# A change to a kernel

A Trainium2 kernel in Tile. Each change is traced through the code before it is run; then its result is given, and at the end why.

## The inputs

From the reference program:

~~~python
D_MODEL = 1024
BATCH = 1
SEQ = 256
DEPTH = 2
CTX_LEN = 256
GRID_W = 64
HEAD_DIM = 64
ROPE_BASE = 10000.0
N_MOD = 9
FFN_DIM = 2816
A_HEADS = 4
A_VDIM = 2 * HEAD_DIM
B_HEADS = 4
B_KDIM = 64
B_VDIM = 128
GATE_RANK = 16
GATE_TAU = 16.0
GLA_CHUNK = 64
C_HEADS = 8
C_KV_HEADS = 2
WINDOW = 128
Q_BLOCK = 128
KEY_SPAN = Q_BLOCK + 2 * WINDOW
NEG_INF = -1e30
MIX_SIZES = (A_HEADS * 2 * HEAD_DIM, A_HEADS * 2 * HEAD_DIM, A_HEADS * A_VDIM,
             B_HEADS * B_KDIM, B_HEADS * B_KDIM, B_HEADS * B_VDIM, 2 * GATE_RANK, B_HEADS * B_VDIM,
             C_HEADS * HEAD_DIM, C_KV_HEADS * HEAD_DIM, C_KV_HEADS * HEAD_DIM, 3 * D_MODEL)
IN_COLS = sum(MIX_SIZES)
SPLITS = tuple(int(s) for s in np.cumsum(MIX_SIZES)[:-1])
kernel_name = 'hybrid_prefix_dit_block'
_first_inputs = setup_inputs
_narrow_inputs = setup_inputs
~~~

The reference program's inputs, by name, type and shape:

~~~text
x: float32 [1, 256, 1024]
c: float32 [1, 1024]
ctx: float32 [1, 256, 1024]
c_ctx: float32 [1024]
w_ada: float32 [2, 1024, 9216]
b_ada: float32 [2, 9216]
norm_g: float32 [2, 3, 1024]
w_ffn1_in: float32 [2, 1024, 5632]
w_ffn1_out: float32 [2, 2816, 1024]
w_ffn2_in: float32 [2, 1024, 5632]
w_ffn2_out: float32 [2, 2816, 1024]
w_mix_in: float32 [2, 1024, 6944]
diff_lambda: float32 [2, 4, 64]
diff_subln: float32 [2, 128]
gla_gate_w: float32 [2, 2, 16, 256]
gla_gate_b: float32 [2, 2, 256]
gla_norm: float32 [2, 128]
swa_sink: float32 [2, 8]
w_br_a: float32 [2, 512, 1024]
w_br_b: float32 [2, 512, 1024]
w_br_c: float32 [2, 512, 1024]
w_mix_out: float32 [2, 1024, 1024]
final_g: float32 [1024]
~~~

## The kernel

This version passes the check below. Parts that the changes do not touch are left out, as marked.

~~~python
import math
from collections import deque
from contextlib import ExitStack
import concourse.bass as bass
import concourse.tile as tile
from concourse import mybir
from concourse._compat import with_exitstack
F32 = mybir.dt.float32
F32R = mybir.dt.float32r
U32 = mybir.dt.uint32
ACTF = mybir.ActivationFunctionType
ALU = mybir.AluOpType
AX = mybir.AxisListType
D = 1024
KD = 8
T = 256
FFN = 2816
KF = FFN // 128
DEPTH = 2
EPS = 1e-6
AQ, AK, AV = 0, 512, 1024
BQ, BK, BV, GLOW, RR = 1536, 1792, 2048, 2560, 2592
CQ, CK = 3104, 3616
GATES = 3872
C_COS, C_SIN, C_TRI, C_WIN, C_ID = 0, 256, 512, 1024, 1280
C_COLS = 1408
N_STAGE, N_SPLIT = 6, 4
N_SLOT = 69
# ... lines 29 to 34 left out
class Ring:
    def __init__(self, pool, n, prefix):
        self.pool, self.prefix, self.count = pool, prefix, 0
        self.free = deque(f"{prefix}{i}" for i in range(n))
        self.n = n
        self.low = n
        self.held = {}
    def get(self, dtype=F32, shape=(128, 512)):
        assert self.free, f"{self.prefix}: none left"
        tag = self.free.popleft()
        self.low = min(self.low, len(self.free))
        self.count += 1
        t = self.pool.tile(list(shape), dtype, name=f"{self.prefix}_t{self.count}", tag=tag, bufs=1)
        self.held[id(t)] = (t, tag)
        return t
    def put(self, *tiles):
        for t in tiles:
            self.free.append(self.held.pop(id(t))[1])
class Unit:
    def __init__(self, src, shape, parts, split=True):
        self.src, self.shape, self.parts, self.split = src, shape, parts, split
        self.raw = self.hi = self.lo = None
        self.turned = 0
        self.far = False
class Halves:
    def __init__(self, views):
        self.views = views
    def __getitem__(self, at):
        p, k, c = at
        return self.views[k // 2][p, k % 2, c]
def f32(ap):
    return ap.bitcast(F32)
@with_exitstack
def trunk_kernel(ctx: ExitStack, tc: tile.TileContext, a: dict, out: bass.AP, dbg=None):
    nc = tc.nc
    const = ctx.enter_context(tc.tile_pool(name="const", bufs=1))
    wp = ctx.enter_context(tc.tile_pool(name="w", bufs=1))
    sp = ctx.enter_context(tc.tile_pool(name="s", bufs=1))
    small = ctx.enter_context(tc.tile_pool(name="small", bufs=4))
    pp = ctx.enter_context(tc.tile_pool(name="pp", bufs=1, space=bass.MemoryType.PSUM))
    dram = ctx.enter_context(tc.tile_pool(name="dram", bufs=1, space=bass.MemoryType.DRAM))
    ctx.enter_context(tc.manual_schedule())
    S = Ring(sp, N_SLOT, "s")
    P = Ring(pp, 8, "p")
    def mm(o, l, r, start=True, stop=True):
        nc.tensor.matmul(o, l, r, start=start, stop=stop)
    def mm3(o, lh, ll, rh, rl, start, stop):
        mm(o, lh, rh, start, False)
        mm(o, lh, rl, False, False)
        mm(o, ll, rh, False, stop)
    def act(o, i, f, **kw):
        nc.scalar.activation(out=o, in_=i, func=f, **kw)
    def tt(o, x, y, op):
        nc.vector.tensor_tensor(out=o, in0=x, in1=y, op=op)
    def stt(o, x, s, y, op0, op1):
        nc.vector.scalar_tensor_tensor(out=o, in0=x, scalar=s, in1=y, op0=op0, op1=op1)
    def split(src, hi, lo):
        act(hi, src, ACTF.Copy)
        tt(lo, src, f32(hi), ALU.subtract)
    def col(v, name):
        t = const.tile([128, 1], F32, name=name)
        nc.vector.memset(t, v)
        return t
    kf = const.tile([128, C_COLS], F32, name="kf")
# ... lines 99 to 105 left out
    ones_d = const.tile([128, 128], F32, name="ones_d")
    nc.vector.memset(ones_d, 1.0 / D)
    sc = const.tile([128, KD, 32], F32, name="sc")
    nc.vector.memset(sc, 0.0)
    pick = const.tile([128, 2, 32], F32, name="pick")
# ... lines 111 to 113 left out
    cols = [const.tile([128, 108], F32, name=f"cols{l}") for l in range(DEPTH)]
    mods = [const.tile([128, 9, KD, 2], F32, name=f"mods{l}") for l in range(DEPTH)]
    sink = const.tile([128, DEPTH, 8], F32, name="sink")
    lamb = const.tile([128, DEPTH], F32, name="lamb")
    NG, BADA, SUB, GN, FG = 0, 24, 96, 97, 98
    xt = [None] * KD
    hh = [None] * KD
    hl = [None] * KD
    raw = {}
    n_part = 0
    def first_loads():
        cr = raw["c"] = S.get()
        nc.sync.dma_start(out=cr[0:8, 0:128], in_=a["c"].rearrange("o (k p) -> (o k) p", p=128))
        nc.scalar.dma_start(out=cr[8:16, 0:128], in_=a["c_ctx"].rearrange("(k p) -> k p", p=128))
        nc.scalar.dma_start(out=kf[:, C_ID:C_ID + 128], in_=a["k_f"][:, C_ID:C_ID + 128])
        for l in range(DEPTH):
            r = raw["rows", l] = S.get()
            nc.gpsimd.dma_start(out=r[24:96, 0:128], in_=a["b_ada"][l].rearrange("(k p) -> k p", p=128))
            nc.gpsimd.dma_start(out=r[0:24, 0:128], in_=a["norm_g"][l].rearrange("n (k p) -> (n k) p", p=128))
            nc.gpsimd.dma_start(out=r[96:97, 0:128], in_=a["diff_subln"][l:l + 1, :])
            nc.gpsimd.dma_start(out=r[97:98, 0:128], in_=a["gla_norm"][l:l + 1, :])
            nc.gpsimd.dma_start(out=r[98:106, 0:128], in_=a["final_g"].rearrange("(k p) -> k p", p=128))
    def token_loads():
        for half in range(2):
            for t in range(4):
                r = raw["t", half, t] = S.get()
                src = a["x"] if t < 2 else a["ctx"]
                nc.sync.dma_start(out=r, in_=src[0, (t % 2) * 128:(t % 2 + 1) * 128, half * 512:(half + 1) * 512])
    def opening():
        cr = raw.pop("c")
        ps = P.get()
        nc.tensor.transpose(ps[:, 0:16], cr[0:16, 0:128], ident[0:16, 0:16])
        act(sc[:, :, 0:1], ps[:, 0:8].rearrange("p (k o) -> p k o", o=1), ACTF.Silu)
        act(sc[:, :, 1:2], ps[:, 8:16].rearrange("p (k o) -> p k o", o=1), ACTF.Silu)
        P.put(ps)
        S.put(cr)
        exp_ln_tables()
    def params(l):
        r = raw.pop(("rows", l))
        ps = P.get()
        nc.tensor.transpose(ps[:, 0:106], r[0:106, 0:128], ident[0:106, 0:106])
        nc.vector.tensor_copy(out=cols[l][:, 0:106], in_=ps[:, 0:106])
        P.put(ps)
        S.put(r)
    def tokens(k):
        half, j = divmod(k, 4)
        ps = P.get()
        for t in range(4):
            nc.tensor.transpose(ps[:, t * 128:(t + 1) * 128], raw["t", half, t][:, j * 128:(j + 1) * 128], ident)
        xt[k] = S.get()
        if k % 2:
            nc.vector.tensor_copy(out=xt[k], in_=ps)
        else:
            act(xt[k], ps, ACTF.Copy)
        square(k, slice(0, 2 * T), ps)
        P.put(ps)
        if j == 3:
            S.put(*[raw.pop(("t", half, t)) for t in range(4)])
    def side_loads():
        nc.sync.dma_start(out=kf[:, 0:C_ID], in_=a["k_f"][:, 0:C_ID])
        for l in range(DEPTH):
            nc.sync.dma_start(out=sink[:, l, :], in_=a["swa_sink"][l:l + 1, :].to_broadcast([128, 8]))
            lp = S.get()
            nc.sync.dma_start(
                out=lp[:, 0:256],
                in_=a["diff_lambda"][l].rearrange("(o i) d -> o (i d)", o=1).to_broadcast([128, 256]),
            )
            v = lp[:, 0:256].rearrange("p (i m d) -> p i m d", i=2, m=2)
            pr = lp[:, 256:384].rearrange("p (i d) -> p i d", i=2)
            tt(pr, v[:, :, 0, :], v[:, :, 1, :], ALU.mult)
            s = small.tile([128, 2], F32, name="lam_s")
            nc.vector.tensor_reduce(out=s, in_=pr, axis=AX.X, op=ALU.add)
            e = small.tile([128, 2], F32, name="lam_e")
            act(e, s, ACTF.Exp)
            lam_init = 0.8 - 0.6 * math.exp(-0.3 * l)
            stt(lamb[:, l:l + 1], e[:, 1:2], lam_init, e[:, 0:1], ALU.subtract, ALU.subtract)
            S.put(lp)
    ada_ps = {}
    def ada_product(l, i, k, w, b0=0, nb=KD):
        if k == 0:
            ada_ps[l, i] = P.get()
        ps = ada_ps[l, i]
# ... lines 196 to 202 left out
        if k == KD - 1:
            ada_done(l, i, ada_ps.pop((l, i)), b0, nb)
    def ada_done(l, i, ps, b0=0, nb=KD, streams_=2):
        tr = S.get()
        nc.vector.transpose(out=tr[:, 0:32 * nb], in_=ps[:, 0:32 * nb])
        P.put(ps)
        m = mods[l][:, i, b0:b0 + nb, 0:streams_]
        def wide(c0):
            c = cols[l][:, c0 + b0:c0 + b0 + nb]
            return c.rearrange("p (b o) -> p b o", o=1).to_broadcast([128, nb, streams_])
        tt(m, tr[:, 0:32 * nb].rearrange("p (b r) -> p b r", r=32)[:, :, 0:streams_], wide(BADA + 8 * i), ALU.add)
        S.put(tr)
        if i % 3 == 1:
            stt(m, m, 1.0, wide(NG + 8 * (i // 3)), ALU.add, ALU.mult)
        elif i in (2, 8):
            nc.vector.tensor_scalar_mul(out=m, in0=m, scalar1=0.5)
    ada_acc = {}
    def ada_step(l, i, k, w):
        ns = 1 if l == DEPTH - 1 and i >= 5 else 2
        if k == 0:
            ada_acc[l, i] = [[S.get(), S.get()] for _ in range(ns)]
        acc = ada_acc[l, i]
        for s in range(ns):
            eng = nc.vector
            for hf in range(2):
                o, x, c = acc[s][hf], w[:, 512 * hf:512 * hf + 512], sc[:, k, s:s + 1]
                if k == 0:
                    eng.tensor_scalar_mul(out=o, in0=x, scalar1=c)
                else:
                    eng.scalar_tensor_tensor(out=o, in0=x, scalar=c, in1=o, op0=ALU.mult, op1=ALU.add)
        if k == KD - 1:
            later(lambda: ada_sum(l, i, ns), 4)
    def ada_sum(l, i, ns):
        acc = ada_acc.pop((l, i))
        ps = P.get()
        for hf in range(2):
            for s in range(ns):
                v = acc[s][hf].rearrange("p (b g c) -> p b g c", g=4, c=32)
                for g in range(4):
                    mm(ps[32 * g:32 * g + 32, 128 * hf:128 * hf + 128].rearrange("p (b c) -> p b c", c=32),
                       pick[:, s, :], v[:, :, g, :], s == 0, s == ns - 1)
        for a_ in acc:
            S.put(*a_)
        ada_done(l, i, ps, streams_=ns)
    def ada_units(l, i):
        def part(k):
            return lambda u: ada_step(l, i, k, u.raw)
        return [
            Unit(a["w_ada"][l, 128 * k:128 * k + 128, D * i:D * i + D], (1, D), [part(k)], split=False)
            for k in range(KD)
        ]
    def first_ada(b0):
        w = {}
        def load_(i, k):
            w[i, k] = S.get()
            c0 = D * i + 128 * b0
            nc.sync.dma_start(out=w[i, k], in_=a["w_ada"][0, 128 * k:128 * k + 128, c0:c0 + 512])
        def product(i, k):
            ada_product(0, i, k, w[i, k], b0, 4)
            S.put(w.pop((i, k)))
        ik = [(i, k) for i in (1, 0) for k in range(KD)]
        return [lambda x=x: load_(*x) for x in ik], [lambda x=x: product(*x) for x in ik]
    def exp_ln_tables():
        nc.scalar.preload_act_table_set("natural_log_exp_and_others")
    def streams(n):
        return [(s, slice(T * s, T * s + T)) for s in range(n // T)]
    st = {}
    put_off = deque()
    def later(f, parts=1):
        put_off.append((n_part + parts, f))
    def square(m, c, x=None):
        x = x or xt[m]
        if m == 0:
            if c.start == 0:
                st["sq"] = S.get()
            act(st["sq"][:, c], x[:, c], ACTF.Square)
        else:
            sq = S.get()
            act(sq[:, c], x[:, c], ACTF.Square)
            tt(st["sq"][:, c], st["sq"][:, c], sq[:, c], ALU.add)
            S.put(sq)
    def rstd_of(ps, c, o, scale=1.0):
        act(o[:, c], ps[:, c], ACTF.Ln, bias=eps, scale=scale)
        act(o[:, c], o[:, c], ACTF.Exp, scale=-0.5)
    def scale_of(c):
        if c.start == 0:
            st["r"] = S.get()
        ps = P.get()
        mm(ps[:, c], ones_d, st["sq"][:, c])
        rstd_of(ps, c, st["r"])
        P.put(ps)
    def modulate(l, ni, ss, ks, beside=False):
        todo = []
        for k, s in ((k, s) for k in ks for s in ss):
            c = slice(T * s, T * s + T)
            if s == 0 and beside:
                hh[k] = S.get(F32R)
                hl[k] = hh[k][:, T:2 * T]
            elif s == 0:
                hh[k], hl[k] = S.get(F32R), S.get(F32R)
            t, shift = S.get(), mods[l][:, 3 * ni, k, s:s + 1]
            stt(t[:, c], xt[k][:, c], mods[l][:, 3 * ni + 1, k, s:s + 1], st["r"][:, c], ALU.mult, ALU.mult)
            act(hh[k][:, c], t[:, c], ACTF.Identity, bias=shift)
            todo.append((k, c, t, shift))
        for k, c, t, shift in todo:
            stt(hl[k][:, c], t[:, c], shift, f32(hh[k][:, c]), ALU.add, ALU.subtract)
            S.put(t)
    def norm_over():
        S.put(st["r"], st["sq"])
    def norm(l, ni, s, n):
        scale_of(slice(T * s, T * s + T))
        modulate(l, ni, (s,), range(KD), n == T)
        if T * s + T == n:
            norm_over()
    def drop_h(beside=False):
        for k in range(KD):
            S.put(hh[k])
            if not beside:
                S.put(hl[k])
    def wblock(w, r0, nk, c0, nc_):
        return w[r0:r0 + 128 * nk, c0:c0 + nc_].rearrange("(k p) c -> p k c", p=128)
    def residual(l, i, m, c, ps, wide=False):
        for s in range(c.start // T, c.stop // T):
            cs = slice(T * s, T * s + T)
            stt(xt[m][:, cs], ps[:, cs], mods[l][:, i, m, s:s + 1], xt[m][:, cs], ALU.mult, ALU.add)
            if wide:
                stt(xt[m][:, cs], ps[:, T:2 * T], mods[l][:, i, m, s:s + 1], xt[m][:, cs], ALU.mult, ALU.add)
    def fm_units(w, c0, width, n, done, rh=None, kd=KD, r0=0, by_stream=False, turned=0, wide=False):
        rh = rh or (lambda k: (hh[k], hl[k]))
        box = {}
        units = []
        nm = (width + 127) // 128
        cols_ = [slice(0, T), slice(T, n)] if by_stream and n > T else [slice(0, n)]
        for k0 in range(0, kd, 4):
            nk = min(4, kd - k0)
            def part(m, c, k0=k0, nk=nk):
                def go(u):
                    if k0 == 0 and c.start == 0:
                        box[m] = P.get()
                    ps = box[m]
                    cs = slice(128 * m, min(128 * m + 128, width))
                    o = ps[0:cs.stop - cs.start, c]
                    if wide:
                        for k in range(nk):
                            h = rh(k0 + k)[0]
                            mm(ps, u.hi[:, k, cs], h, k0 + k == 0, False)
                            mm(ps[:, 0:T], u.lo[:, k, cs], h[:, 0:T], False, k0 + k == kd - 1)
                    for k in range(0 if wide else nk):
                        h = rh(k0 + k)[0]
                        mm(o, u.hi[:, k, cs], h[:, c], k0 + k == 0, False)
                        mm(o, u.lo[:, k, cs], h[:, c], False, False)
                    for k in range(0 if wide else nk):
                        mm(o, u.hi[:, k, cs], rh(k0 + k)[1][:, c], False, k0 + k == kd - 1)
                    def out_():
                        if by_stream == "twice":
                            done(m, ps, c)
                        elif c.stop == n:
                            done(m, ps, slice(0, n))
                        if c.stop == n:
                            P.put(ps)
                    return k0 + nk == kd and out_
                return go
            u = Unit(wblock(w, r0 + 128 * k0, nk, c0, width), (nk, width), [part(m, c) for c in cols_ for m in range(nm)])
            u.cost = nk * nm * n
            u.turned = turned
            units.append(u)
        return units
    def across(before, between, norm_of, after, n):
        seq = []
        if n == T:
            for u in after:
                u.far = True
            u = after[0]
            seq += before + [("prep", u)] + between + [("split", u), lambda: norm_of(0), ("split", after[1])]
            return seq + [("part", u, p) for p in u.parts] + after[1:]
        def parts(us, s, then=None, at=1):
            for i, u in enumerate(us):
                if s == 0:
                    seq.append(("prep", u))
                h = len(u.parts) // 2
                seq.extend(("part", u, p) for p in u.parts[h * s:h * s + h])
                if then and i + 1 == at:
                    seq.append(then)
            return not us and then and seq.append(then)
        for u in after:
            u.far = True
        seq.extend(("split", u) for u in after[:2])
        parts(before, 0)
        parts(before, 1, lambda: norm_of(0), 1)
        seq.extend(("split", u) for u in after[2:])
        seq.extend(between)
        parts(after, 0, lambda: norm_of(1), 2)
        parts(after, 1)
        return seq
    def ffn(l, w_in, w_out, n, gi, after, by_stream=True):
        first, units, last = [], [], []
        wide = n == T
        bounds = [0, KF] if wide else [0, 12, KF]
        for p0, p1 in zip(bounds, bounds[1:]):
            gs = {}
            for b in range(p0, p1, 2):
                sil = {}
                def up(m, ps, c, sil=sil):
                    sil[m] = S.get()
                    if wide:
                        act(sil[m][:, c], ps[:, c], ACTF.Copy)
                        tt(sil[m][:, c], sil[m][:, c], ps[:, T:2 * T], ALU.add)
                        act(sil[m][:, c], sil[m][:, c], ACTF.Silu)
                    else:
                        act(sil[m][:, c], ps[:, c], ACTF.Silu)
                def gate(m, ps, c, b=b, sil=sil, gs=gs):
                    s = sil.pop(m)
                    if wide:
                        act(s[:, T:2 * T], ps[:, c], ACTF.Copy)
                        tt(s[:, T:2 * T], s[:, T:2 * T], ps[:, T:2 * T], ALU.add)
                        tt(s[:, c], s[:, c], s[:, T:2 * T], ALU.mult)
                        g = S.get(F32R)
                        gs[b + m] = (g, g[:, T:2 * T])
                    else:
                        tt(s[:, c], s[:, c], ps[:, c], ALU.mult)
                        gs[b + m] = (S.get(F32R), S.get(F32R))
                    split(s[:, c], gs[b + m][0][:, c], gs[b + m][1][:, c])
                    S.put(s)
                us = fm_units(w_in[l], 128 * b, 256, n, up, by_stream=by_stream and b == 0, wide=wide)
                us += fm_units(w_in[l], FFN + 128 * b, 256, n, gate, by_stream=by_stream and b == 0, wide=wide)
                if b == 0:
                    first = us
                else:
                    units += us
            if p1 == KF:
                units += [lambda: drop_h(wide), exp_ln_tables]
            for cb in range(0, KD, 2):
                end = p1 == KF and cb == KD - 2
                def down(m, ps, c, cb=cb, done=p1 == KF):
                    residual(l, gi, cb + m, c, ps, wide)
                    if done:
                        after(cb + m, c)
                us = fm_units(
                    w_out[l], 128 * cb, 256, n, down, rh=lambda k, gs=gs, p0=p0: gs[p0 + k], kd=p1 - p0, r0=128 * p0,
                    by_stream=end and "twice", wide=wide,
                )
                if end:
                    last = us
                else:
                    units += us
            def free(gs=gs):
                for t in gs.values():
                    S.put(*t[0:1 if wide else 2])
            if p1 < KF:
                units.append(free)
        return first, units, last, free
    def mixer(l, n):
        w = a["w_mix_in"][l]
        lam_init = 0.8 - 0.6 * math.exp(-0.3 * l)
        subg = small.tile([128, 1], F32, name="subg")
        lags_a, lags_c, weights = ((LAGS_A0, LAGS_C0, WEIGHTS0), (LAGS_A1, LAGS_C1, WEIGHTS1))[l]
        aq, ak, av = {}, {}, {}
        bq, bk, bv, bkt = {}, {}, {}, {}
        cq, ck, cv, rr = {}, {}, {}, {}
        glow = {}
        la, kd = {}, {}
        oh = {}
        def rope(ps, nq):
            q, r = S.get(), S.get()
            for g in range(0, 128, 32):
                tt(r[g:g + 32, 0:T], ps[g ^ 32:(g ^ 32) + 32, 0:T], sin[g ^ 32:(g ^ 32) + 32], ALU.mult)
            tt(q[:, 0:T], ps[:, 0:T], cos, ALU.mult)
            if nq > T:
                act(q[:, T:nq], ps[:, T:nq], ACTF.Copy)
            nc.gpsimd.tensor_tensor(out=q[:, 0:T], in0=q[:, 0:T], in1=r[:, 0:T], op=ALU.subtract)
            S.put(r)
            return q
        def keep(dst, b, nq, made):
            def done(m, ps, c):
                q = rope(ps, nq)
                later(lambda: dst.update({b + m: made(q)}), 2 + m)
            return done
        def tm_units(c0, dst):
            box = {}
            units = []
            for k0 in range(0, KD, 2):
                def part(t, k0=k0):
                    def go(u):
                        if k0 == 0:
                            box[t] = P.get()
                        ps = box[t]
                        ts = slice(128 * t, 128 * t + 128)
                        for k in range(2):
                            mm3(ps, hh[k0 + k][:, ts], hl[k0 + k][:, ts], u.hi[:, k, :], u.lo[:, k, :],
                                k0 + k == 0, k0 + k == KD - 1)
                        def out_():
                            dst[t] = S.get()
                            act(dst[t], ps, ACTF.Copy)
                            P.put(ps)
                        return k0 + 2 == KD and out_
                    return go
                units.append(Unit(wblock(w, 128 * k0, 2, c0, 512), (2, 512), [part(t) for t in range(4)]))
                units[-1].cost = 8 * 512
            return units
        def twice(dst, b, nq):
            def done(m, ps, c):
                for i in range(2):
                    h = 2 * (b + m) + i
                    dst[h] = S.get()
                    act(dst[h][0:64, 0:nq], ps[64 * i:64 * i + 64, 0:nq], ACTF.Copy)
                    nc.gpsimd.tensor_copy(out=dst[h][64:128, 0:nq], in_=dst[h][0:64, 0:nq])
            return done
        def bk_done(m, ps, c):
            twice(bk, 0, 2 * T)(m, ps, c)
        def bk_tokens():
            for i in range(2):
                pt = P.get()
                for j in range(2):
                    for h in range(4):
                        nc.tensor.transpose(
                            pt[:, 256 * j + 64 * h:256 * j + 64 * h + 64],
                            bk[h][0:64, 128 * (2 * i + j):128 * (2 * i + j) + 128], ident[0:64, 0:64],
                        )
                bkt[i] = S.get()
                act(bkt[i], pt, ACTF.Copy)
                P.put(pt)
        def ckv_done(m, ps, c):
            if m == 0:
                q = rope(ps, 2 * T)
                def keys():
                    for kv in range(2):
                        home = slice(64 * kv, 64 * kv + 64)
                        kh, kl = ck[kv] = S.get(F32R), S.get(F32R)
                        for i in range(2):
                            act(kh[64 * i:64 * i + 64, :], q[home, :], ACTF.Copy)
                        for i in range(2):
                            nc.gpsimd.tensor_tensor(
                                out=kl[64 * i:64 * i + 64, :], in0=q[home, :], in1=f32(kh[home, :]), op=ALU.subtract)
                    S.put(q)
# ... lines 537 to 540 left out
                def values():
                    pt = P.get()
                    for t in range(4):
                        nc.tensor.transpose(pt[:, 128 * t:128 * t + 128], v[:, 128 * t:128 * t + 128], ident)
                    S.put(v)
                    cv[0] = S.get()
                    act(cv[0], pt, ACTF.Copy)
                    P.put(pt)
                later(values)
        def gate_weights():
            g = glow["w"] = S.get()
            nc.gpsimd.memset(g[0:33, :], 0.0)
            v = g.rearrange("p (h d e) -> p h d e", h=4, d=2)
            for d in range(2):
                nc.gpsimd.dma_start(
                    out=v[16 * d:16 * d + 16, :, d, :], in_=a["gla_gate_w"][l, d].rearrange("r (h e) -> r h e", e=64))
                nc.gpsimd.dma_start(
                    out=v[32:33, :, d, :], in_=a["gla_gate_b"][l, d:d + 1].rearrange("o (h e) -> o h e", e=64))
        def glow_done(m, ps, c):
            glow[0] = S.get()
            act(glow[0][0:32, :], ps[0:32, :], ACTF.Copy)
            nc.vector.memset(glow[0][32:33, :], 1.0)
        def r_done(b):
            def done(m, ps, c):
                t = S.get()
                sigmoid(t, ps, n)
                rr[b + m] = S.get()
                tt(rr[b + m][:, 0:n], t[:, 0:n], ps[:, 0:n], ALU.mult)
                S.put(t)
            return done
        def sigmoid(o, ps, n):
            act(o[:, 0:n], ps[:, 0:n], ACTF.Exp, scale=-1.0)
            act(o[:, 0:n], o[:, 0:n], ACTF.Ln, bias=one)
            act(o[:, 0:n], o[:, 0:n], ACTF.Exp, scale=-1.0)
        def keys_of(s):
            return (0, 512) if s == 0 else (T, T)
        def transposed(p, nk):
            pt = P.get()
            for t in range(nk // 128):
                nc.tensor.transpose(pt[:, 128 * t:128 * t + 128], p[:, 128 * t:128 * t + 128], ident)
            S.put(p)
            o = S.get()
            act(o[:, 0:nk], pt[:, 0:nk], ACTF.Copy)
            P.put(pt)
            return o
        def head_norm(po, n, gcol, o, mul=None):
            sq = S.get()
            act(sq[:, 0:n], po[:, 0:n], ACTF.Square)
            return sq
        def halves(q):
            qs = [S.get(F32R) for _ in range(2)]
            for m in range(2):
                r, o = slice(64 * m, 64 * m + 64), slice(64 - 64 * m, 128 - 64 * m)
                act(qs[m][r, 0:n], q[r, 0:n], ACTF.Copy)
                nc.gpsimd.tensor_tensor(out=qs[m][o, 0:n], in0=q[r, 0:n], in1=f32(qs[m][r, 0:n]), op=ALU.subtract)
            S.put(q)
            return qs
        def doubled(k):
            kh, kl = [S.get(F32R) for _ in range(2)], [S.get(F32R) for _ in range(2)]
            for m in range(2):
                r, o = slice(64 * m, 64 * m + 64), slice(64 - 64 * m, 128 - 64 * m)
                act(kh[m][r, :], k[r, :], ACTF.Copy)
                nc.vector.tensor_copy(out=kh[m][o, :], in_=k[r, :])
                nc.vector.memset(f32(kl[m][o, :]), 0.0)
                nc.gpsimd.tensor_tensor(out=kl[m][r, :], in0=k[r, :], in1=f32(kh[m][r, :]), op=ALU.subtract)
            S.put(k)
            return kh, kl
        def score(o, q, c, kh, kl):
            mm(o, q[:, c], kh, True, False)
            mm(o, q[:, c], kl, False, True)
        def a_items():
            o_ps = {}
            def item(h, s, qb, first, last):
# ... lines 614 to 616 left out
                def s0():
# ... lines 618 to 623 left out
                    v = small.tile([128, 8], F32, name="av_s")
# ... lines 625 to 639 left out
                def s1():
                    box["t"] = transposed(box["p"], nk)
                def s2():
                    if first:
                        o_ps[h] = P.get()
                    for t in range(nk // 128):
                        mm(o_ps[h][:, c], av[k0 // 128 + t][:, 128 * h:128 * h + 128],
                           box["t"][:, 128 * t:128 * t + 128], t == 0, t == nk // 128 - 1)
                    S.put(box["t"])
                    if last:
                        box["sq"] = head_norm(o_ps[h], n, None, None)
                def s3():
                    if last:
                        finish_head(o_ps[h], box["sq"], subg, None, "a", h)
# ... lines 654 to 677 left out
        def c_items():
            o_ps = {}
            def item(hp, s, qb, first, last):
# ... lines 681 to 684 left out
                def s0():
# ... lines 686 to 691 left out
                    v = small.tile([128, 12], F32, name="cv_s")
# ... lines 693 to 712 left out
                def s1():
                    box["t"] = [transposed(p, nk) for p in box["p"]]
# ... lines 715 to 740 left out
                def s0():
                    ps = P.get()
                    mm(ps, glow[0][0:33, ts], glow["w"][0:33, :])
                    e = S.get()
                    act(e, ps, ACTF.Abs)
                    act(e, e, ACTF.Exp, scale=-1.0)
                    act(e, e, ACTF.Ln, bias=one)
                    la[t] = S.get()
                    stt(la[t], ps, 0.0, e, ALU.min, ALU.subtract)
                    P.put(ps)
                    S.put(e)
# ... lines 752 to 811 left out
                    def state(d, ch):
                        return sts[ch // 4][64 * d:64 * d + 64, 128 * (ch % 4):128 * (ch % 4) + 128]
# ... lines 814 to 843 left out
                def s3():
                    finish_head(box["po"], box["sq"], cols[l][:, GN:GN + 1], rr.pop(h), "b", h)
                return [s0, s1, s2, s3]
            return items, [head(h) for h in range(4)]
        def turns(items, lags=(0, 1, 2, 3)):
            out_ = []
            for t in range(len(items) + max(lags[len(i) - 1] for i in items)):
                fs = []
                for s in range(max(len(i) for i in items) - 1, -1, -1):
                    i = t - lags[s]
                    if 0 <= i < len(items) and s < len(items[i]):
                        fs.append(items[i][s])
                out_.append(lambda fs=fs: [f() for f in fs])
            return out_
        def and_then(ts, *more):
            return ts[:-1] + [lambda: [f() for f in (ts[-1], *more)]]
        ys = {}
        def merge_units(br, bi, w_br):
            units = []
            for mb in range(0, KD, 2):
                sg = {}
                def gate(m, ps, c, sg=sg):
                    sg[m] = S.get()
                    sigmoid(sg[m], ps, n)
# ... lines 868 to 888 left out
                if mb == 0:
                    units.append("need " + br)
                units += fm_units(w_br, 128 * mb, 256, n, branch, rh=lambda k: oh[br, k], kd=4)
            def free():
                for h in range(4):
                    S.put(*oh[br, h])
            return units + [free]
        def spread(units, groups):
            todo = deque((g, t, wt) for g, (ts, wt) in groups.items() for t in ts)
            whole = sum(wt for _, _, wt in todo)
            ends = max(i for i, u in enumerate(units) if isinstance(u, str) and u.startswith("need"))
            cost = sum(u.cost for u in units[:ends] if isinstance(u, Unit))
            may, out_, gone, put = set(), [], 0.0, 0.0
            def pop():
                nonlocal put
                _, t, wt = todo.popleft()
                put += wt
                out_.append(t)
            for u in units:
                if isinstance(u, str):
                    what, g = u.split()
                    if what == "may":
                        may.add(g)
                    else:
                        while any(x[0] == g for x in todo):
                            pop()
                elif not isinstance(u, Unit):
                    out_.append(u)
                else:
                    out_.append(("prep", u))
                    for f in u.parts:
                        out_.append(("part", u, f))
                        gone += u.cost / len(u.parts)
                        while todo and todo[0][0] in may and put / whole < gone / cost:
                            pop()
            return out_ + [t for _, t, _ in todo]
        def scaled_subln():
            nc.vector.tensor_scalar_mul(out=subg, in0=cols[l][:, SUB:SUB + 1], scalar1=1.0 - lam_init)
        def free_a():
            for t in range(4):
                S.put(av.pop(t))
        def free_c():
            S.put(*ck.pop(0), *ck.pop(1), cv.pop(0))
        def free_b():
            S.put(bkt.pop(0), bkt.pop(1))
            for t in range(4):
                S.put(bv.pop(t))
        def free_la():
            for t in range(4):
                S.put(la.pop(t), kd.pop(t))
        away = []
        def send():
            for k in range(KD):
                d = dram.tile([128, n], F32, name=f"x{l}{k}", tag=f"x{k}", bufs=1)
                nc.sync.dma_start(out=d, in_=xt[k][:, 0:n])
                S.put(xt[k])
                away.append(d)
        def fetch():
            for k in range(KD):
                xt[k] = S.get()
                nc.sync.dma_start(out=xt[k][:, 0:n], in_=away[k])
        prog = [scaled_subln, send]
        first = fm_units(w, AK, 256, 2 * T, keep(ak, 0, 2 * T, doubled), by_stream=True, turned=256)
        first += fm_units(w, AK + 256, 256, 2 * T, keep(ak, 2, 2 * T, doubled), by_stream=True, turned=256)
        p1 = []
        for b in range(0, 4, 2):
            p1 += fm_units(w, AQ + 128 * b, 256, n, keep(aq, b, n, halves), turned=256)
        p1 += tm_units(AV, av)
        prog += p1
        p2 = fm_units(w, CK, 256, 2 * T, ckv_done, turned=128)
        for b in range(0, 4, 2):
            p2 += fm_units(w, CQ + 128 * b, 256, n, keep(cq, b, n, halves), turned=256)
        p2 += glow_units(w, glow_done) + ["may c"]
        p2 += fm_units(w, BK, 256, 2 * T, bk_done)
        p2 += [lambda: later(bk_tokens)]
        p2 += fm_units(w, BQ, 256, n, twice(bq, 0, n))
        p2 += tm_units(BV, bv)
        p2 += [gate_weights, "may B", "may b"]
        dec, heads = gla_items()
        p2 += merge_units("a", 0, a["w_br_a"][l])
        for b in range(0, 4, 2):
            p2 += fm_units(w, RR + 128 * b, 256, n, r_done(b))
        p2 += merge_units("c", 1, a["w_br_c"][l])
        p2 += merge_units("b", 2, a["w_br_b"][l])
        prog += spread(["may a"] + p2, {
            "a": (and_then(turns(a_items(), lags_a), free_a), weights[0]),
            "c": (and_then(turns(c_items(), lags_c), free_c), weights[1]),
            "B": (and_then(turns(dec), lambda: S.put(glow.pop(0), glow.pop("w"))), weights[2]),
            "b": (and_then(turns(heads), free_b, free_la), weights[3]),
        })
        prog += [fetch, drop_h]
        last, early, late = [], [], []
        for cb in range(0, KD, 2):
            end = cb == KD - 2
            def fin(m, ps, c, cb=cb):
                residual(l, 5, cb + m, c, ps)
                square(cb + m, c)
            us = fm_units(
                a["w_mix_out"][l], 128 * cb, 256, n, fin, rh=lambda k: ys[k], by_stream=end and "twice")
            if end:
                last = us
            else:
                early.append(us[0])
                late.append(us[1])
                if cb >= (2 if n > T else 4):
                    prog += early + late
                    early, late = [], []
        def free_y():
            for k in range(KD):
                S.put(*ys[k])
        return first, prog, last, free_y
    def glow_units(w, done):
        box = {}
        def go(u):
            ps = P.get()
            for k in range(KD):
                mm3(ps[0:32, :], u.hi[:, k, :], u.lo[:, k, :], hh[k], hl[k], k == 0, k == KD - 1)
            done(0, ps, None)
            P.put(ps)
        u = Unit(wblock(w, 0, KD, GLOW, 32), (KD, 32), [go])
        u.cost = KD * 2 * T
        return [u]
    fin = {"t": [], "xg": {}}
    def to_out(m, c):
        square(m, c)
        xg = fin["xg"][m] = S.get()
        nc.vector.tensor_scalar_mul(out=xg[:, c], in0=xt[m][:, c], scalar1=cols[0][:, FG + m:FG + m + 1])
        if m >= 2:
            turned(m - 2)
    def turned(m):
        if m % 4 == 0:
            fin["t"].append([P.get(), P.get()])
        xg = fin["xg"].pop(m)
        for t in range(2):
            nc.tensor.transpose(
                fin["t"][m // 4][t][:, 128 * (m % 4):128 * (m % 4) + 128], xg[:, 128 * t:128 * t + 128], ident)
        S.put(xg)
    def final():
        turned(6)
        turned(7)
        r = small.tile([128, 2], F32, name="final_r")
        ps = P.get()
        for t in range(2):
            mm(ps[:, 2 * t:2 * t + 2], st["sq"][:, 128 * t:128 * t + 128], ones_d[:, 0:2])
        act(r, ps[:, 0:4].rearrange("p (t o) -> p t o", o=2)[:, :, 0], ACTF.Ln, bias=eps)
        act(r, r, ACTF.Exp, scale=-0.5)
        for hf in range(2):
            for t in range(2):
                o = S.get()
                if t:
                    nc.vector.tensor_scalar_mul(out=o, in0=fin["t"][hf][t], scalar1=r[:, t:t + 1])
                    nc.sync.dma_start(out=out[128 * t:128 * t + 128, 512 * hf:512 * hf + 512], in_=o)
                else:
                    act(o, fin["t"][hf][t], ACTF.Copy, scale=r[:, t:t + 1])
                    nc.scalar.dma_start(out=out[128 * t:128 * t + 128, 512 * hf:512 * hf + 512], in_=o)
    def mixed(units, fill, every=1):
        fill = list(fill)
        out_, seen = [], 0
        for u in units:
            out_.append(u)
            if isinstance(u, Unit):
                seen += 1
                if seen % every == 0 and fill:
                    out_.append(fill.pop(0))
        return out_ + fill
    N2 = 2 * T
    def ada_of(l, which):
        return [u for i in which for u in ada_units(l, i)]
    f1 = [ffn(l, a["w_ffn1_in"], a["w_ffn1_out"], N2, 2, square, l > 0) for l in range(DEPTH)]
    f2 = [ffn(0, a["w_ffn2_in"], a["w_ffn2_out"], N2, 8, square), ffn(1, a["w_ffn2_in"], a["w_ffn2_out"], T, 8, to_out)]
    mx = [mixer(0, N2), mixer(1, T)]
    (early_loads, early), (late_loads, late) = (first_ada(b) for b in (0, 4))
    up, gate, up2 = f1[0][0][0:2], f1[0][0][2:4], f1[0][1][0:2]
    firsts = [up[0], gate[0], up2[0]]
    for u in firsts:
        u.far = True
    prog = [opening] + [lambda k=k: tokens(k) for k in range(KD)] + late_loads[0:8] + [lambda: ahead(3)] + late_loads[8:]
    prog += early[0:7] + [lambda: [params(l) for l in range(DEPTH)]]
    prog += early[7:13] + [("split", up[0]), lambda: scale_of(slice(0, 2 * T))] + early[13:]
    prog += [
        lambda: modulate(0, 0, (0, 1), range(4)), ("split", gate[0]), ("split", up2[0]),
        up[0], *late[0:8], gate[0], *late[8:],
        lambda: modulate(0, 0, (0, 1), range(4, 8)), norm_over, up2[0], up[1], gate[1], up2[1],
    ]
    prog += mixed(f1[0][1][2:], [side_loads] + ada_of(0, (2, 4, 3, 5, 7, 6, 8)))
    prog += across(f1[0][2], [f1[0][3]], lambda s: norm(0, 1, s, N2), mx[0][0], N2)
    prog += mx[0][1]
    prog += across(mx[0][2], [mx[0][3]], lambda s: norm(0, 2, s, N2), f2[0][0], N2)
    prog += mixed(f2[0][1], ada_of(1, (1, 0, 2, 4, 3, 5, 7)))
    prog += across(f2[0][2], [f2[0][3]], lambda s: norm(1, 0, s, N2), f1[1][0], N2)
    prog += mixed(f1[1][1], ada_of(1, (6,)))
    prog += across(f1[1][2], [f1[1][3]], lambda s: norm(1, 1, s, N2), mx[1][0], N2)
    prog += mx[1][1]
    rest = ada_of(1, (8,))
    prog += across(mx[1][2], [mx[1][3]] + rest[:3], lambda s: norm(1, 2, s, T), f2[1][0], T)
    prog += mixed(f2[1][1], rest[3:], 2) + f2[1][2] + [f2[1][3], final]
    flat = []
    for p in prog:
        if isinstance(p, Unit):
            flat.append(("prep", p))
            flat += [("part", p, g) for g in p.parts]
        else:
            flat.append(p)
    todo = [p[1] for p in flat if isinstance(p, tuple) and p[0] == "prep"]
    left = {id(u): len(u.parts) for u in todo}
    ring = [u for u in todo if u.split and not u.far]
    def split_unit(u, src, hi, lo):
        t = u.turned
        if t:
            v = src[:, :, 0:t].rearrange("p k (h a s f) -> p k h s a f", a=2, s=2, f=16)
            vh = hi[:, :, 0:t].rearrange("p k (h s a f) -> p k h s a f", a=2, s=2, f=16)
            vl = lo[:, :, 0:t].rearrange("p k (h s a f) -> p k h s a f", a=2, s=2, f=16)
            for s in range(2):
                split(v[:, :, :, s], vh[:, :, :, s], vl[:, :, :, s])
        if t < u.shape[1]:
            split(src[:, :, t:], hi[:, :, t:], lo[:, :, t:])
    def load(u):
        nk, ncol = u.shape
        t = wp.tile([128, 1024], F32, name=f"wr{n_load}", tag="wr", bufs=N_STAGE)
        if u.split:
            u.raw = t[:, 0:nk * ncol].rearrange("p (k c) -> p k c", k=nk)
        else:
            u.raw = t
        nc.sync.dma_start(out=u.raw, in_=u.src)
    def part(u):
        nk, ncol = u.shape
        if u.far:
            u.bufs = [[S.get(F32R) for _ in range(2)] for _ in range(2)]
            views = [[b.rearrange("p (k c) -> p k c", k=2) for b in pair] for pair in u.bufs]
            u.hi, u.lo = (Halves(v) for v in views)
            for i in range(2):
                split_unit(u, u.raw[:, 2 * i:2 * i + 2], views[0][i], views[1][i])
        else:
            th = wp.tile([128, 1024], F32R, name=f"wh{n_ring}", tag="wh", bufs=N_SPLIT)
            tl = wp.tile([128, 1024], F32R, name=f"wl{n_ring}", tag="wl", bufs=N_SPLIT)
            u.hi = th[:, 0:nk * ncol].rearrange("p (k c) -> p k c", k=nk)
            u.lo = tl[:, 0:nk * ncol].rearrange("p (k c) -> p k c", k=nk)
            split_unit(u, u.raw, u.hi, u.lo)
    def raw_is_over(u):
        return u.hi is not None if u.split else not left[id(u)]
    parted = [u for u in todo if u.split]
    for i, u in enumerate(parted):
        u.at = i
    n_ring = n_load = over = n_part = 0
    def ahead(upto=len(todo)):
        nonlocal n_load, n_ring, over
        while True:
            if n_load < upto and (n_load < N_STAGE or raw_is_over(todo[n_load - N_STAGE])):
                load(todo[n_load])
                n_load += 1
            elif over < len(parted) and not left[id(parted[over])]:
                over += 1
            elif (
                n_ring < len(ring) and ring[n_ring].raw is not None and ring[n_ring].at < over + N_SPLIT
                and (n_ring < N_SPLIT or not left[id(ring[n_ring - N_SPLIT])])
            ):
                part(ring[n_ring])
                n_ring += 1
            else:
                break
    first_loads()
# ... lines 1150 to 1155 left out
    for p in flat:
        if callable(p):
            p()
        elif p[0] == "split":
            if p[1].raw is not None:
                part(p[1])
        elif p[0] == "part":
            n_part += 1
            while put_off and put_off[0][0] < n_part:
                put_off.popleft()[1]()
            u = p[1]
            if u.far and u.hi is None:
                part(u)
            end = p[2](u)
            left[id(u)] -= 1
            if u.far and not left[id(u)]:
                S.put(*u.bufs[0], *u.bufs[1])
            ahead()
            if end:
                end()
_INS = ['x', 'c', 'ctx', 'c_ctx', 'w_ada', 'b_ada', 'norm_g', 'w_ffn1_in', 'w_ffn1_out', 'w_ffn2_in', 'w_ffn2_out',
        'w_mix_in', 'diff_lambda', 'diff_subln', 'gla_gate_w', 'gla_gate_b', 'gla_norm', 'swa_sink',
        'w_br_a', 'w_br_b', 'w_br_c', 'w_mix_out', 'final_g']
def constants():
# ... lines 1180 to 1182 left out
    colm = np.tile(np.arange(64, dtype=np.float32), T // 64)
# ... lines 1184 to 1187 left out
    f[:, C_COS:C_COS + T] = np.tile(np.cos(ang), (2, 1))
    f[:, C_SIN:C_SIN + T] = np.tile(sign * np.sin(ang), (2, 1))
    i = np.arange(128)
    same = (i[:, None] // 64) == (i[None, :] // 64)
# ... lines 1192 to 1198 left out
def kernel(**inputs):
# ... lines 1200 to 1208 left out
    for name, v in given.items():
        arrays[f"in_{name}_dram"] = v
        aps[name] = nc.dram_tensor(f"in_{name}_dram", v.shape, _mybir.dt.from_np(v.dtype), kind="ExternalInput").ap()
    out = nc.dram_tensor("out_0_dram", (T, D), F32, kind="ExternalOutput").ap()
# ... lines 1213 to 1217 left out
~~~

## The check

Each version is built for the chip and then run in the instruction-level simulator with its race detector on. The run must end, and the outputs must be finite and agree with the reference within bounds. A version can fail by a data race, a semaphore race, a deadlock, NaN or inf, wrong values, a read of memory that it has not written, or a refusal by the build. The simulator fills memory that was never written with NaN and refuses most reads of bytes that still belong to an earlier tile. Tile gives a tile its slot at its first write; tiles of one tag take their slots in the order in which the code first writes them, while other ready work may be reordered; a deadlock over slots is found when the kernel is built.

## Change 1, to the kernel above

~~~diff
--- before.py
+++ after.py
@@ -231,7 +231,7 @@
                 else:
                     eng.scalar_tensor_tensor(out=o, in0=x, scalar=c, in1=o, op0=ALU.mult, op1=ALU.add)
         if k == KD - 1:
-            later(lambda: ada_sum(l, i, ns), 4)
+            later(lambda: ada_sum(l, i, ns), 4 if ns == 2 else 10)
     def ada_sum(l, i, ns):
         acc = ada_acc.pop((l, i))
         ps = P.get()
@@ -292,6 +292,9 @@
         rstd_of(ps, c, st["r"])
         P.put(ps)
     def modulate(l, ni, ss, ks, beside=False):
+        def low(k, c, t, shift):
+            stt(hl[k][:, c], t[:, c], shift, f32(hh[k][:, c]), ALU.add, ALU.subtract)
+            S.put(t)
         todo = []
         for k, s in ((k, s) for k in ks for s in ss):
             c = slice(T * s, T * s + T)
@@ -304,14 +307,15 @@
             stt(t[:, c], xt[k][:, c], mods[l][:, 3 * ni + 1, k, s:s + 1], st["r"][:, c], ALU.mult, ALU.mult)
             act(hh[k][:, c], t[:, c], ACTF.Identity, bias=shift)
             todo.append((k, c, t, shift))
-        for k, c, t, shift in todo:
-            stt(hl[k][:, c], t[:, c], shift, f32(hh[k][:, c]), ALU.add, ALU.subtract)
-            S.put(t)
+            if beside and len(todo) > 1:
+                low(*todo.pop(0))
+        for x in todo:
+            low(*x)
     def norm_over():
         S.put(st["r"], st["sq"])
     def norm(l, ni, s, n):
         scale_of(slice(T * s, T * s + T))
-        modulate(l, ni, (s,), range(KD), n == T)
+        modulate(l, ni, (s,), range(KD))
         if T * s + T == n:
             norm_over()
     def drop_h(beside=False):
@@ -372,9 +376,12 @@
         if n == T:
             for u in after:
                 u.far = True
-            u = after[0]
-            seq += before + [("prep", u)] + between + [("split", u), lambda: norm_of(0), ("split", after[1])]
-            return seq + [("part", u, p) for p in u.parts] + after[1:]
+            seq += [("prep", u) for u in before + after] + [("split", u) for u in after[:2]]
+            seq += [("part", u, p) for u in before for p in u.parts]
+            seq += [("split", u) for u in after[2:]] + between
+            ps = [("part", u, p) for u in after for p in u.parts]
+            seq += ps[:3] + [lambda: scale_of(slice(0, T)), ps[3], lambda: norm_of(range(0, 4)), ps[4]]
+            return seq + [lambda: norm_of(range(4, 8))] + ps[5:] + [norm_over, free_ey]
         def parts(us, s, then=None, at=1):
             for i, u in enumerate(us):
                 if s == 0:
@@ -394,6 +401,19 @@
         parts(after, 0, lambda: norm_of(1), 2)
         parts(after, 1)
         return seq
+    ey = {}
+    def before_norm(l, ni):
+        for k in range(KD):
+            ey[k] = (S.get(F32R), S.get(F32R))
+            shift = mods[l][:, 3 * ni, k, 0:1].to_broadcast([128, 2])
+            split(shift, ey[k][0][:, T:T + 2], ey[k][1][:, T:T + 2])
+    def scaled(l, ni, k):
+        g, (h, lo) = mods[l][:, 3 * ni + 1, k, 0:1], ey[k]
+        act(h[:, 0:T], xt[k][:, 0:T], ACTF.Copy, scale=g)
+        stt(lo[:, 0:T], xt[k][:, 0:T], g, f32(h[:, 0:T]), ALU.mult, ALU.subtract)
+    def free_ey():
+        for k in range(KD):
+            S.put(*ey.pop(k))
     def ffn(l, w_in, w_out, n, gi, after, by_stream=True):
         first, units, last = [], [], []
         wide = n == T
@@ -410,6 +430,22 @@
                         act(sil[m][:, c], sil[m][:, c], ACTF.Silu)
                     else:
                         act(sil[m][:, c], ps[:, c], ACTF.Silu)
+                def up_early(m, ps, c, sil=sil):
+                    s, bias = S.get(), small.tile([128, 1], F32, name="bias")
+                    nc.vector.tensor_copy(out=bias, in_=ps[:, T:T + 1])
+                    tt(s[:, 0:T], ps[:, 0:T], st["r"][:, 0:T], ALU.mult)
+                    act(s[:, 0:T], s[:, 0:T], ACTF.Silu, bias=bias)
+                    sil[m] = s
+                def gate_early(m, ps, c, sil=sil, gs=gs):
+                    s, g, bias = sil.pop(m), S.get(), small.tile([128, 1], F32, name="bias")
+                    nc.vector.tensor_copy(out=bias, in_=ps[:, T:T + 1])
+                    tt(g[:, 0:T], ps[:, 0:T], st["r"][:, 0:T], ALU.mult)
+                    stt(s[:, 0:T], g[:, 0:T], bias, s[:, 0:T], ALU.add, ALU.mult)
+                    S.put(g)
+                    h = S.get(F32R)
+                    gs[m] = (h, h[:, T:2 * T])
+                    split(s[:, 0:T], gs[m][0][:, 0:T], gs[m][1][:, 0:T])
+                    S.put(s)
                 def gate(m, ps, c, b=b, sil=sil, gs=gs):
                     s = sil.pop(m)
                     if wide:
@@ -425,7 +461,10 @@
                     S.put(s)
                 us = fm_units(w_in[l], 128 * b, 256, n, up, by_stream=by_stream and b == 0, wide=wide)
                 us += fm_units(w_in[l], FFN + 128 * b, 256, n, gate, by_stream=by_stream and b == 0, wide=wide)
-                if b == 0:
+                if b == 0 and n == T:
+                    first = fm_units(w_in[l], 0, 256, T + 2, up_early, rh=lambda k: ey[k])
+                    first += fm_units(w_in[l], FFN, 256, T + 2, gate_early, rh=lambda k: ey[k])
+                elif b == 0:
                     first = us
                 else:
                     units += us
@@ -434,12 +473,12 @@
             for cb in range(0, KD, 2):
                 end = p1 == KF and cb == KD - 2
                 def down(m, ps, c, cb=cb, done=p1 == KF):
-                    residual(l, gi, cb + m, c, ps, wide)
+                    residual(l, gi, cb + m, c, ps, wide and cb < KD - 2)
                     if done:
                         after(cb + m, c)
                 us = fm_units(
                     w_out[l], 128 * cb, 256, n, down, rh=lambda k, gs=gs, p0=p0: gs[p0 + k], kd=p1 - p0, r0=128 * p0,
-                    by_stream=end and "twice", wide=wide,
+                    by_stream=end and "twice", wide=wide and not end,
                 )
                 if end:
                     last = us
@@ -976,12 +1015,14 @@
             "B": (and_then(turns(dec), lambda: S.put(glow.pop(0), glow.pop("w"))), weights[2]),
             "b": (and_then(turns(heads), free_b, free_la), weights[3]),
         })
-        prog += [fetch, drop_h]
+        prog += [fetch, drop_h] + [lambda: before_norm(l, 2)] * (n == T)
         last, early, late = [], [], []
         for cb in range(0, KD, 2):
             end = cb == KD - 2
             def fin(m, ps, c, cb=cb):
                 residual(l, 5, cb + m, c, ps)
+                if n == T:
+                    scaled(l, 2, cb + m)
                 square(cb + m, c)
             us = fm_units(
                 a["w_mix_out"][l], 128 * cb, 256, n, fin, rh=lambda k: ys[k], by_stream=end and "twice")
@@ -1079,9 +1120,8 @@
     prog += mixed(f1[1][1], ada_of(1, (6,)))
     prog += across(f1[1][2], [f1[1][3]], lambda s: norm(1, 1, s, N2), mx[1][0], N2)
     prog += mx[1][1]
-    rest = ada_of(1, (8,))
-    prog += across(mx[1][2], [mx[1][3]] + rest[:3], lambda s: norm(1, 2, s, T), f2[1][0], T)
-    prog += mixed(f2[1][1], rest[3:], 2) + f2[1][2] + [f2[1][3], final]
+    prog += across(mx[1][2], [mx[1][3]], lambda ks: modulate(1, 2, (0,), ks, True), f2[1][0], T)
+    prog += mixed(f2[1][1], ada_of(1, (8,)), 2) + f2[1][2] + [f2[1][3], final]
     flat = []
     for p in prog:
         if isinstance(p, Unit):
~~~

### Trace

1. Hunks in order. (a) `later(..., 4 if ns == 2 else 10)`: delay of `ada_sum` for one-stream steps, so two S slots are held longer. (b) `modulate`: helper `low` writes `hl[k]` and frees `t`, lagging one behind when `beside`. (c) `norm` no longer passes `beside`. (d) `across`, `n == T` branch: new order of prep, split, part, `scale_of`, `norm_of`, plus `norm_over, free_ey`. (e) `ey`, `before_norm`, `scaled`, `free_ey`: 16 F32R slots, columns 0:T the scaled token, T:T+2 the shift. (f) `up_early`, `gate_early`: read PSUM columns 0:258 and `st["r"]`. (g) `first` for n == T becomes four units with width T+2. (h) `down`: the last block is no longer wide. (i) mixer: `before_norm` after `drop_h`, `scaled` in `fin`. (j) top level: `ada_of(1, (8,))` moves whole into the ffn2 mix.

2. Hunk (a): `put_off` is examined only at its head, so a deadline of n+10 could hold back a shorter one. One-stream steps are l=1, i=5,6,7,8. Steps 5 and 7 sit in `f2[0][1]`, 6 early in `f1[1][1]`, 8 in `f2[1][1]`. `f2[0][1]` has 20+12+20+9 = 61 units and the fill is 56, so step 7 ends about five units before the end, with more parts following. Step 6 is filled in after eight units of 61. The mixer's `later(keys)` calls come well behind both. Closed.

3. Hunk (b): with `beside`, k=0 appends one entry; after k=1 `todo` has two and `low` runs for k=0. After k=3 the tail loop runs `low` for k=3. Each `t` is put once. `hh[k]` is one 512-column tile, high half written by `act`, low half by `stt`; the wide parts read all 512 columns. Closed by `for x in todo: low(*x)`. Hunk (c): the remaining callers of `norm` all use N2, so `beside` would be false anyway.

4. Hunk (e), first trip: `before_norm` for k=0 gets two slots and `split(shift, ...)` writes T:T+2 of both. `mods[1][:, 6]` comes from `ada_done(1, 6)` in f1[1]. `scaled` needs `mods[1][:, 7]`, written in f2[0]. The matmuls read `h[:, 0:258]`, all written by `scaled` and `before_norm`. The final trip k=7 is in `fin` with cb=6, m=1. Output 258 fp32 columns fit one 2 KiB bank. Is W·shift separate from r? Columns 0:T are multiplied by r, column T becomes the bias: correct algebra.

5. Slot count at the crossing: xt 8, ys 16, ey 16, far splits 16, sq and a temporary 2, giving 58 of 69. `free_y` then returns 16. Closed.

6. Hunk (d), loads: `todo` order is the two `before` units then four `after` units, and the parts run in that order. Far units are not in `ring`, and `parted` positions stop `ring` units beyond them until `over` moves. Each `split` whose raw is absent is retried by `if u.far and u.hi is None: part(u)`. No cycle seen.

7. Hunk (d), order of parts against `st["r"]`. Is `up_early` always run after `scale_of`? The list `first` holds up units k0=0 and k0=4, then gate units k0=0 and k0=4. With width 256, `nm` = 2, and `cols_` is one slice 0:258, so each unit has two parts:
ps[0] = up k0=0 m=0; ps[1] = up k0=0 m=1; ps[2] = up k0=4 m=0; ps[3] = up k0=4 m=1; ps[4] = gate k0=0 m=0.
The sequence is `ps[:3] + [lambda: scale_of(slice(0, T)), ps[3], ...]`. For ps[2], `return k0 + nk == kd and out_` gives 4 + 4 == 8, so `out_` is returned. The main loop then does `end = p[2](u)`, `ahead()`, `if end: end()`, in that same iteration. `c.stop == n` is 258 == 258, so `done(0, ps, slice(0, 258))` runs `up_early(0, ...)` before the `scale_of` entry is reached.

8. What does that call read? `tt(s[:, 0:T], ps[:, 0:T], st["r"][:, 0:T], ALU.mult)`. The last printed assignment of `st["r"]` is in `scale_of` with c.start == 0, for `norm(1, 1, 0, N2)`. Its `norm_over` ran `S.put(st["r"], st["sq"])` before the whole layer 1 mixer. The dictionary entry was not removed, so Python raises nothing. `st["sq"]` is replaced in `square(0, ...)`, but `st["r"]` is not replaced there. Could unseen lines of `finish_head` or `merge_units` set it? Nothing printed does, and the stale binding follows from the printed calls.

9. What happens to that old tile? `S.free` is first in, first out, and the mixer takes far more than 69 tiles, so its tag, `bufs=1`, is handed to new tiles. A new tile of that tag gets the slot at its first write only once the old tile is released, and a release depends on every access of the old tile. The access in `up_early(0)` is now one of them. It reads `ps`, whose matmuls read `ey`, built from `xt` after `residual` over the mixer result. That result depends on mixer tiles that reused the ring, including the one taking this tag. Each waits for the other: the first write of the new tile for the release, the release for the late read, the late read for the mixer. `manual_schedule` keeps the late read behind the waiting write as well.

10. m=1 is sound: ps[3] follows `scale_of`. `gate_early` comes at ps[6] and ps[7], also after it. `free_ey` follows all of ps[5:]. `norm_over` follows both `norm_of` calls. Only m=0 of up is early.

11. Hunk (h): the last `down` with wide off has n = T and one column slice. `rh(k)[1]` is `g[:, T:2T]`, indexed 0:T, and `residual` adds only `ps[:, 0:T]`. Consistent. Hunk (j): f2[1][1] has 40 up/gate units before the down blocks, and eight fills every two units finish by unit 16, so `mods[1][:, 8]` is ready. Closed.

12. Weighing: the one fault is the read of the released `st["r"]` in `up_early(0)`. A stale binding would give wrong values if the slot were untracked, or a refused read if the slot had simply changed owner. Since the release waits for all accesses, a cycle over the slot is met first, when the kernel is built. The forecast is a deadlock.

Verdict before the run: it deadlocks (chance of passing: 4 in 100).

### Result

The version deadlocked.

~~~text
DeadlockException: Deadlock detected!
Tile s_t973_14241 (needed by I-14242, InstTensorTensor from kernel.py::88) is waiting for a slot of tag 's65' of pool 's' (bufs=1); all of that tag's slots are held by s_t903_13680.
Tile wr415_14284 (needed by I-14285, InstDMACopy from kernel.py::1152) is waiting for a slot of tag 'wr' of pool 'w' (bufs=6); all of that tag's slots are held by wr409_13971, wr410_14012, wr411_14065, wr412_14118, wr413_14188, wr414_14238.
If the tiles on a line above must be live at the same time, raise bufs= for their tag or give some of them another tag.
  line 1253, in kernel: with _tile.TileContext(nc) as tc:
~~~

## Trying a fix

Steps 7 to 9 found it. `s_t903`, holding 's65', fits the layer 1 `st["r"]` that `up_early(0)` reads late; `s_t973` fits a `rope` temporary written through `tt`. The `wr` line is backlog. The repair is to run `scale_of` before `ps[2]`, whose end calls `up_early(0)`.

~~~diff
--- before.py
+++ after.py
@@ -381,5 +381,5 @@
             seq += [("split", u) for u in after[2:]] + between
             ps = [("part", u, p) for u in after for p in u.parts]
-            seq += ps[:3] + [lambda: scale_of(slice(0, T)), ps[3], lambda: norm_of(range(0, 4)), ps[4]]
+            seq += ps[:2] + [lambda: scale_of(slice(0, T)), ps[2], ps[3], lambda: norm_of(range(0, 4)), ps[4]]
             return seq + [lambda: norm_of(range(4, 8))] + ps[5:] + [norm_over, free_ey]
         def parts(us, s, then=None, at=1):
~~~

`scale_of` now binds a live tile before both `up_early` calls, and `st["sq"]` is complete because every `before` part has ended. The old tile gets no late access, so its slot can be released. One S slot is taken one part earlier, after `free_y` returned 16, and three PSUM banks are in use. What remains is a second fault in the new early path or in left-out lines; the printed counts leave room, so a pass is likely. Chance of passing: 88 in 100.

The patched version passed the check.

The pass confirms that moving `scale_of` before `ps[2]` removes the deadlock, which cures the fault; the patched version was not run on a chip. It does not show which instruction held `s_t903`. The patch gives up one planned overlap: `ps[2]` no longer stands ahead of the norm's product in TensorE's order. The change's other hunks passed only together, so none is proven alone.

## Why change 1 failed

A tag with `bufs=1` passes to a new tile only when its old tile has no access left. `S.put` only moves the tag back in Python; it neither ends the tile's accesses nor unbinds `st["r"]`. The rule comes from the way Tile releases a slot.

Before the change, `across` ran `norm_of(0)`, and with it `scale_of`, ahead of every part of `after`, and nothing in those parts read `st["r"]`.

On a chip. The build stops while the instructions are being ordered, so no program exists and nothing reaches a chip.

The trace in hindsight. Steps 7 to 9 decided it: the early `out_`, the stale binding and the reused tag.

Step 1 has two slips. "four units with width T+2" is wrong: the width is 256 and n is T+2 = 258, as step 7 uses. "read PSUM columns 0:258" is wrong: `up_early` and `gate_early` read 0:T and T:T+1, that is 0:257.

Step 9's "`manual_schedule` keeps the late read behind the waiting write as well" is a guess; the data dependence suffices without it. Step 8's "before the whole layer 1 mixer" is too wide: `norm_over` runs after the stream 0 parts of the first two AK units, which belong to that mixer. The argument does not change, since the name is stale from then on.

The result settles step 12's doubt between a deadlock, a refused read and wrong values. The pass of the patched version agrees with the closures of the other hunks without proving each one. The trace named no second fault, and none showed.

To carry over. When a norm's scale is applied in a callback after the product, list the parts in order and find the first one that returns `out_`. It must come after the `S.get` that rebinds the scale, because a name left in a dictionary after `S.put` can keep an old `bufs=1` tile alive.
